# A change to a kernel

A Trainium2 kernel in raw Bass. Each change is traced through the code before it is run; then its result is given, and at the end why.

## The inputs

From the reference program:

~~~python
D_MODEL = 1024
BATCH = 1
SEQ = 1024
DEPTH = 2
DEC_BATCH = 8
DEC_SEQ = 1
PAST_LEN = 2048
PAGE_SIZE = 128
N_AB = (DEPTH + 1) // 2
N_C = DEPTH // 2
D_A = D_MODEL // 2
DK_A = 128
H_A = D_A // DK_A
DV_A = D_A // H_A
CHUNK_A = 64
D_B = D_MODEL // 2
HD_B = 64
H_B = D_B // HD_B
N_KV_B = 2
REP_B = H_B // N_KV_B
CMP_BLOCK = 32
CMP_STRIDE = 16
CMP_HIDDEN = 2 * HD_B
SEL_BLOCK = 64
N_SEL = 16
N_LOCAL = 2
WINDOW = 512
WIN_BLOCK = 128
QB_SEL = 64
D_C = D_MODEL
CHUNK_C = 128
G_C = 8
GC_DIM = D_C // G_C
D_FF = 4 * D_MODEL
A_COLS = 4 * D_A
KV_COLS = 2 * N_KV_B * HD_B
B_COLS = D_B + 3 * KV_COLS + 3 * H_B
AB_COLS = A_COLS + B_COLS
ATT_SCALE = HD_B ** -0.5
EPS = 1e-6
BIG = 1e6
kernel_name = "hgrn2_nsa_gmlp_hybrid_step"
_drawn_inputs = setup_inputs
def setup_inputs(seed: int = 0) -> dict:
    key = jax.random.key(seed)
    ks = jax.random.split(key, 32)
    nrm = lambda k, shape, scale: jax.random.normal(k, shape, jnp.float32) * scale
    n_pages = PAST_LEN // PAGE_SIZE
    n_pool = (DEC_BATCH * n_pages * 5) // 4
    w_buf = min(WINDOW, PAST_LEN)
    page_table = jax.random.permutation(ks[0], n_pool)[:DEC_BATCH * n_pages].reshape(DEC_BATCH, n_pages).astype(jnp.int32)
    return {
        "x_prompt": nrm(ks[1], (BATCH, SEQ, D_MODEL), 1.0),
        "x_sample": nrm(ks[2], (DEC_BATCH, DEC_SEQ, D_MODEL), 1.0),
        "cache_cmp_kv": nrm(ks[3], (N_AB, n_pool, PAGE_SIZE, 2, N_KV_B, HD_B), 1.0),
        "cache_sel_kv": nrm(ks[4], (N_AB, n_pool, PAGE_SIZE, 2, N_KV_B, HD_B), 1.0),
        "state_win_kv": nrm(ks[5], (N_AB, DEC_BATCH, w_buf, 2, N_KV_B, HD_B), 1.0),
        "state_hgrn": nrm(ks[6], (N_AB, DEC_BATCH, H_A, DK_A, DV_A), 0.5),
        "page_table": page_table,
        "norm_mix": 1.0 + nrm(ks[7], (DEPTH, D_MODEL), 0.1),
        "norm_ffn": 1.0 + nrm(ks[8], (DEPTH, D_MODEL), 0.1),
        "norm_final": 1.0 + nrm(ks[9], (D_MODEL,), 0.1),
        "w_in_ab": nrm(ks[10], (N_AB, D_MODEL, AB_COLS), D_MODEL ** -0.5),
        "w_out_ab": nrm(ks[11], (N_AB, D_A + D_B, D_MODEL), (D_A + D_B) ** -0.5),
        "hgrn_lower_bounds": nrm(ks[12], (N_AB, D_A), 0.5),
        "hgrn_norm": 1.0 + nrm(ks[13], (N_AB, DV_A), 0.1),
        "cmp_pe": nrm(ks[14], (N_AB, 2, CMP_BLOCK, HD_B), 0.1),
        "cmp_w1": nrm(ks[15], (N_AB, 2, CMP_BLOCK * HD_B, CMP_HIDDEN), (CMP_BLOCK * HD_B) ** -0.5),
        "cmp_w2": nrm(ks[16], (N_AB, 2, CMP_HIDDEN, HD_B), CMP_HIDDEN ** -0.5),
        "w_in_c": nrm(ks[17], (N_C, D_MODEL, 2 * D_C), D_MODEL ** -0.5),
        "ln_c_g": 1.0 + nrm(ks[18], (N_C, D_C), 0.1),
        "ln_c_b": nrm(ks[19], (N_C, D_C), 0.1),
        "w_s": nrm(ks[20], (N_C, G_C, CHUNK_C, CHUNK_C), CHUNK_C ** -0.5),
        "b_s": 1.0 + nrm(ks[21], (N_C, G_C, CHUNK_C), 0.1),
        "w_out_c": nrm(ks[22], (N_C, D_C, D_MODEL), D_C ** -0.5),
        "w_ffn1": nrm(ks[23], (DEPTH, D_MODEL, D_FF), D_MODEL ** -0.5),
        "w_ffn2": nrm(ks[24], (DEPTH, D_FF, D_MODEL), D_FF ** -0.5),
    }
def setup_inputs(seed=0):
    import zlib
    import numpy as np
    out = dict(_drawn_inputs(seed))
    spreads = {}
    factors = {}
    for name, (base, spread) in spreads.items():
        noise = np.random.default_rng([zlib.crc32(name.encode()), seed]).standard_normal(out[name].shape)
        drawn = base * np.exp(spread * noise) if base else spread * noise
        out[name] = __import__('jax').numpy.asarray(drawn.astype(out[name].dtype))
    for name, factor in factors.items():
        out[name] = (out[name] * factor).astype(out[name].dtype)
    return out
~~~

## The kernel

This version passes the check below. Parts that the changes do not touch are left out, as marked.

~~~python
from contextlib import ExitStack
import concourse.bass as bass
from concourse import mybir
F32 = mybir.dt.float32
F32R = mybir.dt.float32r
BF16 = mybir.dt.bfloat16
I32 = mybir.dt.int32
U8 = mybir.dt.uint8
ALU = mybir.AluOpType
ACT = mybir.ActivationFunctionType
AX = mybir.AxisListType
P = 128
D = 1024
SEQ = 1024
NB = 8
T = SEQ + NB
TC = T // 3
KT = D // P
NT = SEQ // P
# ... lines 20 to 23 left out
NCMP_P = 63
# ... lines 25 to 29 left out
def build(nc, x_prompt, x_sample, cache_cmp, cache_sel, state_win, state_hgrn, page_table,
# ... lines 31 to 35 left out
    with ctx:
        A = KT * T * 4
        base = (nc.sbuf_base + 31) // 32 * 32
        R_H = base
        R_X = R_H + A
        R_W = R_X + 2 * A
        R_G = R_W + 2 * 4 * UNIT + 4 * 8 * UNIT
        R_C = R_G + 2 * A
        def at(name, off, shape, dt=F32):
            return nc.alloc_sbuf_tensor_at(name, shape, dt, offset=off)
# ... lines 46 to 57 left out
        psum = ctx.enter_context(nc.psum_tensor("psum", [P, 8, 512], F32))
# ... lines 59 to 76 left out
        xhi = at("xhi", R_X, [P, KT, T], F32R)
        xlo = at("xlo", R_X + A, [P, KT, T], F32R)
# ... lines 79 to 111 left out
        uT = at("uT", R_G, [P, KT, T])
        vC = at("vC", R_G + A, [P, NT, D])
        lng = at("lng", R_H, [P, D])
        lnb = at("lnb", R_H + 4096, [P, D])
        ws_raw = at("ws_raw", R_H + 8192, [P, 8, P])
        wsT = at("wsT", R_H + 12288, [P, 8, P])
        bsb = at("bsb", R_H + 16384, [P, 8, P])
        vCs = at("vCs", R_H + 20480, [NB, D])
        ws00 = at("ws00", R_H + 24576, [NB, 8])
        i8w = at("i8w", R_H + 24608, [NB, 8, NB])
        vstat = at("vstat", R_H + 24864, [P, 9, 2, 6])
        vagg = at("vagg", R_H + 25760, [P, 9, 4])
        hg = at("hg", R_X, [P, KT, T])
        ytok = at("ytok", R_X + A, [P, NT, D])
        ytok_s = at("ytok_s", R_W, [NB, D])
        s_const = sem("const_ready")
        s_gain = sem("gains_landed")
        X_PARTS = ((0, 2), (2, 5), (5, KT))
        s_x = [sem(f"tokens_landed_or_hidden_spilled{part}") for part in range(3)]
        s_xT = sem("token_transposes")
# ... lines 132 to 135 left out
        unit_done = sem("unit_done")
# ... lines 137 to 146 left out
        x_free = sem("operand_tile_free")
# ... lines 148 to 151 left out
        dve_c = sem("dve_chain")
# ... lines 153 to 155 left out
        def link(eng, ins):
            s, k = (dve_c, "dve") if eng == "dve" else (act_c, "act")
            chain[k] += 1
            ins.then_inc(s, 1)
            return s, chain[k]
# ... lines 161 to 164 left out
        phases = {}
# ... lines 166 to 169 left out
        for name, n in (("ab_t", 16), ("ab_n", 10), ("ab_out", 8), ("ffn0", 2), ("c_v", 8), ("c_u", 8), ("c_out", 8), ("ffn1", 2)):
            plan(name, n)
        def wcols(w, c0, width):
            return w.rearrange("(k p) n -> p k n", p=P)[:, :, c0:c0 + width]
        def sp_units(sp, first, sources, rows=8):
# ... lines 175 to 184 left out
        def sp_ffn(sp, layer, first):
            w1 = w_ffn1[layer].rearrange("(k p) n -> p k n", p=P)
            w2 = w_ffn2[layer].rearrange("(k p) n -> p k n", p=P)
            def fast_unit(u):
                if u <= 2:
                    if u == 1:
                        sp.wait_ge(w_ready, first + 2)
                    else:
                        sp.wait_ge(unit_done, first - 1)
# ... lines 194 to 225 left out
            def part_back(x):
                c, o = divmod(x, 7)
                slot = x % 6
# ... lines 229 to 239 left out
                sp.dma_start(part_raw[slot][:, :, :], a_spill[o].rearrange("p (h t) -> p h t", h=2) if c == 7 else b_spill[c, o])\
# ... lines 241 to 317 left out
        def pool_out(pool, layer, first):
# ... lines 319 to 358 left out
            if layer:
# ... lines 360 to 364 left out
                pool.wait_ge(v_pool, pool_at(layer, "scaled"))
                pool.tensor_tensor(row, row, hT[:, KT - 1, :], ALU.add).then_inc(v_pool, 1)
        def pool_split(pool, first, count):
            def unit(u, o):
                s, r = u % 4, u % 2
                pool.wait_ge(w_landed[r], o * 8 + 16 * (u // 2 + 1))
                if u >= 4:
                    pool.wait_ge(unit_done, o + (u - 3))
                raw = wraw[:, r, :]
                pool.tensor_tensor(whl[:, s, 0, :], raw, zeroc[:, 0:1].to_broadcast([P, UNIT]),
                                   ALU.add).then_inc(w_hi, 1)
                pool.wait_ge(w_hi, o + (u + 1))
                pool.tensor_tensor(whl[:, s, 1, :], raw, whl[:, s, 0, :].bitcast(F32),
                                   ALU.subtract).then_inc(w_ready, 1)
            start = first
            while start < min(4, first + count):
                unit(start, 0)
                start += 1
            n = (first + count - start) // 4
            if n:
                with pool.Fori(0, n) as i:
                    for j in range(4):
                        unit(start + j, i * 4)
# ... lines 388 to 395 stand in the diff
                    w = whl[:, slot, wh, k * stride + c0:k * stride + c0 + P]
                    for c in range(3):
                        last = pe.matmul(psum[:, 3 * bset + c, 0:TC], w,
                                         rhs[ah][:, k0 + k, c * TC:(c + 1) * TC],
                                         start=(k == 0 and n == 0), stop=(k == kn - 1 and n == 2))
                if release and k < kn - 1:
                    last.then_inc(release, 1)
            last.then_inc(inc, 1)
# ... lines 404 to 411 left out
        def t_product_pair(pe, slot, rhs, inc, tiles, inside, freed=None, passes=PASSES, halves=False):
# ... lines 413 to 416 left out
            for k, b in steps:
                if b == 0:
                    if k in inside:
                        inside[k]()
                    pe.wait_ge(tiles[0], tiles[1] + (k + 1))
# ... lines 422 to 425 left out
                for n, (wh, ah) in enumerate(passes):
                    for c in range(3):
                        last = pe.matmul(bank_of(3 * b + c), whl[:, slot + b, wh, k * P:(k + 1) * P],
                                         cut(rhs[ah], k, c),
                                         start=(k == 0 and n == 0), stop=(k == KT - 1 and n == 2))
                if k == KT - 1:
                    last.then_inc(inc, 1)
        def n_product(pe, slot, bank, tile, inc, n_inc):
            lo, m = tile * P, (P if tile < NT else NB)
            for k in range(KT):
                for n, (wh, ah) in enumerate(PASSES):
                    w = whl[:, slot:slot + 2, wh, k * P:(k + 1) * P]
                    last = pe.matmul(psum[0:m, bank, 0:256].rearrange("m (a b) -> m a b", a=2),
                                     (xhi, xlo)[ah][:, k, lo:lo + m], w,
                                     start=(k == 0 and n == 0), stop=(k == KT - 1 and n == 2))
            last.then_inc(inc, n_inc)
        def n_products_by_k(pe, slot, inc, tiles, inside):
            for k, t0, t1 in [(k, t0, t0 + 3) for t0 in (0, 3) for k in range(4)] + [(k, 0, 6) for k in range(4, KT)]:
                if k == 5:
                    inside()
                pe.wait_ge(tiles[0], tiles[1] + (k + 1))
                if k == 0:
                    pe.wait_ge(f_h, 7 + t0 // 3 + F0)
                for t in range(t0, t1):
                    for n, (wh, ah) in enumerate(PASSES):
                        last = pe.matmul(psum[:, t, 0:256].rearrange("m (a b) -> m a b", a=2),
                                         (xhi, xlo)[ah][:, k, t * P:(t + 1) * P],
                                         whl[:, slot:slot + 2, wh, k * P:(k + 1) * P],
                                         start=(k == 0 and n == 0), stop=(k == KT - 1 and n == 2))
                    if k == KT - 1:
                        last.then_inc(inc, 1)
        def act_high(act, n, h_wait, x_free, k0=0, k1=KT):
            for k in range(k0, k1):
                h_wait(act, k)
                if k == 0 and x_free:
                    act.wait_ge(unit_done, x_free)
                act.activation(xhi[:, k, :], hT[:, k, :], ACT.Copy, scale=gains[:, n, k:k + 1]).then_inc(n_hi, 1)
        def act_high_behind(act, n, h_wait, last_unit):
# ... lines 464 to 470 stand in the diff
        def dve_low(dve, n, k):
            dve.wait_ge(n_hi, 8 * n + k + 1)
            dve.scalar_tensor_tensor(xlo[:, k, :], hT[:, k, :], gains[:, n, k:k + 1], xhi[:, k, :].bitcast(F32),
                                     ALU.mult, ALU.subtract).then_inc(n_lo, 1)
        def norm_tiles(n):
            return (acc, sqb) if n == 2 else (acc_mlp, sqb_mlp)
        def act_squares(act, n, k0, k1, h_wait):
            for k in range(k0, k1):
# ... lines 479 to 485 left out
        def pool_adds(pool, n, k0, k1):
            for k in range(k0, k1):
# ... lines 488 to 492 left out
        def pool_norm_units(pool, n, first):
            pool_adds(pool, n, 1, 5)
            pool_split(pool, first, 1)
            pool_adds(pool, n, 5, 6)
            pool_split(pool, first + 1, 1)
# ... lines 498 to 517 left out
        def pe_square_sums_sample(pe, layer):
            pe.wait_ge(n_acc, 7 * (2 * layer + 1))
            pe.matmul(psum[:, 6, 0:NB], ones[:, :], acc_mlp[:, SEQ:T], start=True, stop=True).then_inc(n_ss, 1)
# ... lines 521 to 525 left out
        def dve_factor_sample(dve, layer, dst):
            dve.wait_ge(n_ss, layer + 1)
            dve.tensor_scalar(dst[:, SEQ:T], psum[:, 6, 0:NB], 1.0 / D, EPS, ALU.mult, ALU.add).then_inc(n_ms, 1)
        def dve_factor_squared(dve, layer, dst):
            dve.wait_ge(n_sum, 2 * layer + 1)
            dve.tensor_scalar(dst[:, 0:SEQ].rearrange("p (a t) -> p a t", a=2), psum[:, 6:8, :], 1.0 / D, EPS,
# ... lines 532 to 542 left out
        def act_spread(act, i, dst):
            act.wait_ge(n_b, 2 * i + 1)
            act.activation(dst[:, 0:SEQ].rearrange("p (a t) -> p a t", a=2), psum[:, 6:8, :], ACT.Copy).then_inc(n_R0, 1)
            act.wait_ge(n_b, 2 * i + 2)
            act.activation(dst[:, SEQ:T], psum[:, 6, 0:NB], ACT.Copy).then_inc(n_R, 1)
# ... lines 548 to 583 left out
        def act_mlp():
# ... lines 585 to 587 left out
            for u in range(1, 16):
                for i in range(4 if u == 1 else 0, 7):
                    order += {0: [f"copy1_{u}"], 2: [f"relu_{u}", f"square_{u}"], 3: [f"copy5_{u}"]}.get(i, [])
# ... lines 591 to 601 left out
        def dve_mlp():
# ... lines 603 to 611 left out
            for j in range(49):
# ... lines 613 to 616 left out
                order += {47: ["g49", "g50"], 48: ["g52"]}.get(j, [f"g{j + 2}"])
# ... lines 618 to 623 left out
        def pool_mlp():
            order = [f"{u}.{x}" for u in range(1, 16) for x in (POOL_UNIT if u > 1 else POOL_FIRST)]
            order += [f"c{c}.{x}" for c in range(7) for x in POOL_OUT]
            return order + [f"plain{q}" for q in range(8)] + ["scaled", "with_residual"]
# ... lines 628 to 635 left out
        def fast_weights(first, u, i, x):
            place_ = (7 * (u - 1) + i) % 6
            slot = (first + (3, 0, 1)[place_ // 2]) % 4
            off = 512 * (place_ % 2)
            return whl[:, slot, x, off:off + 512].rearrange("p (k m) -> p k m", k=4)
# ... lines 641 to 656 left out
        def out_block(first, c, i, g):
            if i == 4:
                return second_sum(g)
            k0, odd = {0: (0, 0), 1: (2, 1), 2: (2, 0), 3: (0, 1), 5: (2, 0), 6: (0, 0)}[i]
            return out_raw(first, c, g)[:, :, :].rearrange("p k (a b m) -> p k a b m", a=2, b=2)[:, k0:k0 + 2, :, odd, :]
        def out_entry(c, i, g):
            return 14 * c + 2 * ORDER.index(i) + g
        def ring_place(first, n, x):
            n = 2 if n == 105 else (n + 3) % 6
            slot = (first + (3, 0, 1)[n // 2]) % 4
            off = 512 * (n % 2)
            return whl[:, slot, x, off:off + 512]
# ... lines 669 to 703 left out
        def fast_operand(i, x):
            if i in (0, 2, 5):
                k0, h = ((0, 0), None, (4, 0), None, None, (4, 1))[i]
# ... lines 707 to 801 left out
        def act_ffn(act, layer, first, behind=None):
            gain = gains[:, 2 * layer + 1, :]
            def high(u, i):
                if u > 15:
                    return
                raw = raw_unit(first, u)
                x = (raw[:, 0:4, 0:P], raw[:, 4:8, P:2 * P], raw[:, 4:8, 0:P], raw[:, 4:8, P:2 * P],
                     raw[:, 0:4, 0:P], raw[:, 4:8, 0:P], raw[:, 0:4, P:2 * P])[i]
                n = 7 * (u - 1) + i
                if i < 3:
                    act.wait_ge(m_rows[(u - 1) % 2], CACHE_ROWS[(u - 1) % 2] + 16 * ((16 if u % 2 else 15) * layer + (u - 1) // 2 + 1))
                else:
                    act.wait_ge(v_pool, pool_at(layer, f"{u}." + ("s1", "s2", "s4", "s3")[i - 3]))
                if n < 6:
                    act.wait_ge(unit_done, first + n // 2)
                else:
                    act.wait_ge(v_done, 309 * layer + n - 5)
                act.activation(fast_weights(first, u, i, 0), x, ACT.Copy).then_inc(sA, 1)
            def sums_high(x, after):
                act.wait_ge(sD, dve_at(layer, after))
                act.activation(shi[:, x, :, :], ssum[:, x, :, :], ACT.Copy).then_inc(sA, 1)
            def first_relu(m):
                act.wait_ge(unit_done, first + 2)
# ... lines 825 to 838 left out
            def out_high(n):
# ... lines 840 to 856 left out
                act.activation(out_weights(first, n, 0), x, ACT.Copy).then_inc(sA, 1)
            def part_high(x):
                act.wait_ge(s_wr[x % 4], part_landed(layer, x))
                act.activation(part_hi[x % 6][:, :, :], part_raw[x % 6][:, :, :], ACT.Copy).then_inc(sA, 1)
            for k in range(4):
                act.activation(ssum[:, S_T1, k, :], hT[:, k, 0:HT], ACT.Copy, scale=gain[:, k:k + 1]).then_inc(sA, 1)
# ... lines 863 to 868 left out
            for k in range(4):
                act.activation(ssum[:, S_T3, k, :], hT[:, k, HT:T], ACT.Copy, scale=gain[:, k:k + 1]).then_inc(sA, 1)
            high(1, 2)
            def copy_first(u):
# ... lines 873 to 875 left out
                act.activation(quarters(copy1), two_banks(banks_of(u)[0]), ACT.Copy).then_inc(sA, 1)
# ... lines 877 to 882 left out
            def copy_fourth(u):
# ... lines 884 to 886 left out
                act.activation(quarters(copy5), two_banks(banks_of(u)[3]), ACT.Copy).then_inc(sA, 1)
# ... lines 888 to 893 left out
            high(1, 4)
# ... lines 895 to 897 left out
            high(1, 5)
            copy_fourth(1)
            high(1, 6)
            for i in range(3):
                high(2, i)
            for u in range(1, 16):
                for i in range(4 if u == 1 else 0, 7):
# ... lines 905 to 911 left out
                    high(ahead // 7 + 1, ahead % 7)
# ... lines 913 to 933 left out
        def dve_ffn(dve, layer, first, behind=None):
# ... lines 935 to 937 left out
            def operand_sum(x, k0, dst, minus):
                for k in range(4):
                    dve.scalar_tensor_tensor(ssum[:, dst, k, :], x[:, k, :], gain[:, k0 + k:k0 + k + 1], ssum[:, minus, k, :],
# ... lines 941 to 1024 left out
            for j in range(49):
# ... lines 1026 to 1038 left out
                for x in {47: (49, 50), 48: (52,)}.get(j, (j + 2,)):
# ... lines 1040 to 1066 left out
        c_vn = sem("gmlp_v_normed")
        c_st = sem("gmlp_stats")
        c_sd = sem("gmlp_std")
        c_us = sem("gmlp_u_scaled")
        c_u = sem("gmlp_u_gelu")
        c_mix = sem("gmlp_mixed")
        c_y = sem("gmlp_y")
        c_hi = sem("gmlp_hi")
        c_lo = sem("gmlp_lo")
        c_res = sem("gmlp_residual")
        c_mw = sem("gmlp_mix_weights_ready")
        def sp_gmlp(sp):
# ... lines 1079 to 1085 left out
            sp.dma_start(bsb[:, :, :].rearrange("p g t -> p (g t)"),
# ... lines 1087 to 1093 left out
            pool.affine_select(out=ws_raw[:, :, :], in_=ws_raw[:, :, :], compare_op=ALU.is_ge, fill=0.0,
                               base=0, pattern=[[0, 8], [-1, P]], channel_multiplier=1)\
                .then_inc(c_tril, 1)
        def pool_gmlp_low(pool):
            for g in range(8):
# ... lines 1099 to 1105 stand in the diff
                if pair == 0:
                    n_products_by_k(pe, u % 4, part_done, (n_lo, 8 * 2), lambda: pe_sums(pe, 2))
                if pair == 1:
                    pe_spread(pe, 1)
                for t in range(0 if pair else 6, NT + 1):
# ... lines 1111 to 1115 left out
                    n_product(pe, u % 4, n % 6, t, part_done if t < NT else unit_done,
                              1 if t < NT else 2)
            for k in range(KT):
# ... lines 1119 to 1123 left out
                                            ws_raw[:, g, :], ident[:, :])
                    last.then_inc(c_wT, 1)
                u = phases["c_u"] + k
                pe.wait_ge(w_ready, u + 1)
                if k < 2:
# ... lines 1129 to 1153 stand in the diff
                          x_free if n == KT - 1 else None)
        def act_gmlp(act):
            act_std(act, 2)
            for pair in range(4):
                u = phases["c_v"] + 2 * pair
                for t in range(NT + 1):
                    n = pair * 9 + t
                    cols = slice(256 * pair, 256 * pair + 256)
                    if t < NT:
# ... lines 1163 to 1165 left out
                        act.activation(vC[:, t, cols], psum[:, n % 6, 0:256], ACT.Gelu_apprx_tanh,
                                       scale=rstd[:, 2, t:t + 1]).then_inc(c_v, 1)
                    else:
                        act.wait_ge(unit_done, u + 2)
                        act.wait_ge(s_spill, 16 * 6)
                        act.activation(vCs[:, cols], psum[0:NB, n % 6, 0:256], ACT.Gelu_apprx_tanh,
# ... lines 1172 to 1186 stand in the diff
                if k == 0:
                    dve.wait_ge(n_R, 3)
                dve.tensor_tensor(thirds(uT[:, k, :]), pset(k % 2), thirds(uT[:, KT - 1, :]), ALU.mult).then_inc(c_us, 1)
            dve_rstd(dve, 2)
            dve.wait_ge(s_spill, 16 * 6)
            s, v = link("dve", dve.memset(vagg[:, :, :], 1.0))
            dve.wait_ge(s, v)
            for t in range(NT + 1):
                m = P if t < NT else NB
                src = vC[:, t, :] if t < NT else vCs[:, :]
# ... lines 1197 to 1201 left out
            scaled(0)
            dve.wait_ge(c_sd, 1)
            dve.wait_ge(c_in, 16 * 5)
            for g in range(8):
                dve.tensor_scalar(i8w[:, g, :], ident[0:NB, 0:NB], ws00[:, g:g + 1], None, ALU.mult)\
                    .then_inc(c_mw, 1)
            s, v = link("dve", dve.reciprocal(vagg[:, :, 3], vagg[:, :, 2]))
            dve.wait_ge(s, v)
            for t in range(NT + 1):
                m = P if t < NT else NB
                src = vC[:, t, :] if t < NT else vCs[:, :]
# ... lines 1213 to 1215 left out
                s, v = link("dve", dve.tensor_tensor(src, src, lng[0:m, :], ALU.mult))
                dve.wait_ge(s, v)
                dve.tensor_tensor(src, src, lnb[0:m, :], ALU.add).then_inc(c_vn, 1)
                if t % 2 == 1:
                    scaled((t + 1) // 2)
# ... lines 1221 to 1236 stand in the diff
                dve.tensor_tensor(u3, u3, mixed, ALU.mult).then_inc(c_y, 1)
                dve.wait_ge(c_y, g + 1)
            for n in range(KT):
                if n == KT - 1:
# ... lines 1241 to 1243 left out
                dve.wait_ge(unit_done, phases["c_out"] + n + 1)
# ... lines 1245 to 1292 left out
        def sp_ab(sp):
# ... lines 1294 to 1308 left out
            for x in range(3):
                sp.wait_ge(a_v, 9 * (x + 2))
                cols = slice(256 * x, 256 * x + 256)
                sp.dma_start(kvs[0:SEQ, cols].rearrange("(i p) c -> p i c", p=P), kvst[:, :, :]).then_inc(a_st, 16)
                sp.dma_start(kvs[SEQ:T, cols], kvst_s[:, :]).then_inc(a_st, 16)
# ... lines 1314 to 1322 left out
        def pe_ab(pe):
# ... lines 1324 to 1330 left out
            t_product_pair(pe, 0, (xhi, xlo), unit_done, (n_lo, 0), inside, passes=((0, 0), (1, 0), (0, 1)))
            for u in range(2, 16):
                pe.wait_ge(w_ready, u + 1)
                pe.wait_ge(a_ps, u - 1)
                t_product(pe, u % 4, u % 2, (xhi, xlo), 0, KT, P, 0, unit_done)
            pe.wait_ge(a_wgs, 4)
            pe.wait_ge(a_ps, 15)
            for k in range(KT):
                for n in range(2):
                    for c in range(3):
                        last = pe.matmul(psum[0:56, c, 0:TC], wgs[:, k, :], (xhi, xlo)[n][:, k, c * TC:(c + 1) * TC],
                                         start=(k == 0 and n == 0), stop=(k == KT - 1 and n == 1))
            last.then_inc(a_g, 1)
            for pair in range(5):
# ... lines 1345 to 1348 left out
                for t in range(NT + 1):
# ... lines 1350 to 1362 left out
                    n_product(pe, u % 4, (n + 4) % 6, t, part_done if t < NT else unit_done,
                              1 if t < NT else 2)
        def act_ab(act):
# ... lines 1366 to 1374 left out
            act.activation(thirds(gateT[:, :]), psum[0:56, 0:3, 0:TC], ACT.Copy).then_inc(a_gs, 1)
# ... lines 1376 to 1401 left out
        def dve_ab(dve):
# ... lines 1403 to 1405 left out
            for u in range(16):
                kind, j = u // 4, u % 4
                dve.wait_ge(unit_done, u + 1)
# ... lines 1409 to 1425 left out
            for pair in range(5):
                u = phases["ab_n"] + 2 * pair
                for t in range(NT + 1):
# ... lines 1429 to 1435 left out
                    else:
                        dve.wait_ge(unit_done, u + 2)
# ... lines 1438 to 1605 left out
        def pool_mid(pool):
# ... lines 1607 to 1611 left out
            pool.wait_ge(unit_done, AB_END)
# ... lines 1613 to 1632 left out
        def dve_mid(dve):
# ... lines 1634 to 1681 left out
            def joined(x):
# ... lines 1683 to 1690 left out
                for z in range(2):
                    own_ = psum[:, 2 + k, 128 * z:128 * z + 128].rearrange("p (g m) -> p g m", g=2)[:, :, 0:n]
                    dst = hid[:, k, :, :].rearrange("p g (m z) -> p z g m", z=2)[:, z, :, 0:min(n, 64)]
                    ins = dve.tensor_tensor(dst, own_, p2s[:, :, 0:n], ALU.add)
# ... lines 1695 to 1723 left out
            dve.wait_ge(unit_done, AB_END)
            dve.tensor_scalar(kE[:, :, SEQ:T], fT[:, :, SEQ:T], -1.0, 1.0, ALU.mult, ALU.add).then_inc(g_k0, 1)
# ... lines 1726 to 1753 left out
            dve.scalar_tensor_tensor(gT[:, :, SEQ:T], oss[:, 0, :].rearrange("p (h b) -> p h b", h=NH), hgain,
                                     gT[:, :, SEQ:T], ALU.mult, ALU.mult).then_inc(g_ys, 1)
# ... lines 1756 to 1789 left out
        def act_mid(act):
            def pairs(x, part=slice(0, 4)):
                c, k = divmod(x, 2)
                for gi, half, g in half_groups(x)[part]:
# ... lines 1794 to 1802 left out
                    act.activation(dst, src, ACT.Copy).then_inc(m_xp, 1)
            def gelu(x):
                c, k = divmod(x, 2)
                n = NCMP_P if c == 0 else NCMP_S
                if x < JOINED:
                    act.wait_ge(m_h, x + 1)
                    w = NCMP_P + 2 if c == 0 else NCMP_S
                    src = psum[:, 2 + k, 0:2 * w].rearrange("p (g n) -> p g n", g=2)[:, :, 0:n]
                else:
                    act.wait_ge(m_hp, x - JOINED + 1)
                    src = hid[:, k, :, 0:n]
                if c == 0:
                    s, v = link("act", act.activation(hbias[:, k:k + 1], psum[:, 2 + k, 64:65], ACT.Copy))
                    act.wait_ge(s, v)
                elif x < JOINED:
                    act.wait_ge(m_o, c)
                act.activation(hid[:, k, :, 0:n], src, ACT.Gelu_apprx_tanh, bias=hbias[:, k:k + 1]).then_inc(m_hg, 1)
            def keys(c):
# ... lines 1821 to 1823 left out
                act.activation(kbT[:, :, :].rearrange("p h t -> p (h t)"), psum[:, 5, :], ACT.Copy).then_inc(g_kev, 1)
            def high(c):
                act.wait_ge(g_y, c + 1)
                t = slice(c * P, (c + 1) * P)
                act.activation(xhi[:, 0:NH, t], gT[:, :, t], ACT.Copy).then_inc(g_hi, 1)
# ... lines 1829 to 1847 left out
            act.wait_ge(unit_done, AB_END)
# ... lines 1849 to 1854 left out
            for k in range(2):
                for s in range(2):
                    act.activation(xq[k][:, :, :].rearrange("p g (e n) -> p g e n", e=8)[:, :, :, 64 + s],
                                   psum[:, 4, 16 * k + 8 * s:16 * k + 8 * s + 8].unsqueeze(1).to_broadcast([P, 2, 8]),
                                   ACT.Copy).then_inc(m_pv, 1)
# ... lines 1860 to 1863 left out
            for l in range(2, LEVELS):
# ... lines 1865 to 1872 left out
                if l == 6:
# ... lines 1874 to 1877 left out
                    act.activation(hv[64:P, :, :, 64:P], av[64:P, :, :, :], ACT.Copy).then_inc(g_ha, 1)
                    act.activation(hv[0:64, :, :, 0:64], av[0:64, :, :, :], ACT.Copy).then_inc(g_ha, 1)
# ... lines 1880 to 1918 left out
            act.activation(xhi[:, 0:NH, SEQ:T], gT[:, :, SEQ:T], ACT.Copy).then_inc(g_hi, 1)
# ... lines 1920 to 2103 left out
        def sp_mid(sp):
# ... lines 2105 to 2110 left out
            sp.wait_ge(unit_done, AB_END)
            sp.wait_ge(a_st, 64 * 3)
            for e in range(2):
                sp.dma_start(rows[:, 0, :, 256 * e:256 * e + 256],
                             kvs[0:SEQ, 0:256].rearrange("(m p e) c -> e p m c", p=P, e=2)[e]).then_inc(m_rowp, 16)
# ... lines 2116 to 2130 left out
            sp.dma_start(kvp[:, :, :], kvs[0:SEQ, 256:768].rearrange("(i p) c -> p i c", p=P)).then_inc(p_kv, 16)
            sp.dma_start(kvnew[:, :], kvs[SEQ:T, :]).then_inc(m_kn, 16)
# ... lines 2133 to 2220 left out
        def act_keys(act):
            for n in range(8):
# ... lines 2223 to 2225 left out
                act.activation(kh[:, bg, c], psum[:, 5 + n % 3, :], ACT.Copy).then_inc(p_kd, 1)
# ... lines 2227 to 2248 left out
        def act_queries(act, i, first, end):
# ... lines 2250 to 2253 left out
            for q, high, low in query_parts(i)[first:end]:
                act.activation(high, q, ACT.Copy).then_inc(p_qh, 1)
        def dve_queries(dve, i, first, end):
            dve.wait_ge(p_qh, 2 * i + end)
            for q, high, low in query_parts(i)[first:end]:
                dve.tensor_tensor(low, q, high.bitcast(F32), ALU.subtract).then_inc(p_ql, 1)
        def pe_nsa(pe):
# ... lines 2261 to 2264 left out
            def scores(n):
# ... lines 2266 to 2274 left out
                if kind == "c":
# ... lines 2276 to 2280 left out
                    for h in range(HB):
                        r = slice(64 * (h % 2), 64 * (h % 2) + 64)
                        c0 = (h // 2) * NCMP_P
# ... lines 2284 to 2302 left out
                for b0 in range(0, nb, 4):
# ... lines 2304 to 2313 left out
                    if diag_:
                        c0 = (nb - 1 - b0) * P
# ... lines 2316 to 2348 left out
            def values(n):
# ... lines 2350 to 2363 left out
                else:
                    lo = 0 if kind == "s" else max(0, i - 4)
                    c0 = (128 if kind == "s" else 384) + 64 * (h // 4)
# ... lines 2367 to 2400 left out
        def act_nsa(act):
# ... lines 2402 to 2421 left out
            def evacuate(n):
                kind, i, h = jobs[n]
                if kind == "t":
                    act.wait_ge(p_T, banks_done(n))
                    act.activation(xhi[:, 4:8, i * P:(i + 1) * P],
                                   psum[:, 4 + first_bank[n] % 2, :].rearrange("p (u t) -> p u t", u=4),
                                   ACT.Copy).then_inc(p_ea, 1)
# ... lines 2429 to 2460 left out
        def dve_nsa(dve):
# ... lines 2462 to 2485 left out
            def low_half(n):
                kind, i, h = jobs[n]
                dve.wait_ge(p_ea, banks_done(n))
                dve.tensor_tensor(xlo[:, 4:8, i * P:(i + 1) * P],
                                  psum[:, 4 + first_bank[n] % 2, :].rearrange("p (u t) -> p u t", u=4),
                                  xhi[:, 4:8, i * P:(i + 1) * P].bitcast(F32), ALU.subtract).then_inc(p_tl, 1)
# ... lines 2492 to 2605 left out
        kn = at("kn", R_H + 18016, [P, NB])
# ... lines 2607 to 2753 left out
        def act_sample_step(act, x, bank):
            act.wait_ge(p_T, step_done(x))
            if x == 0:
                act.activation(qs[:, :], psum[0:NB, bank, :], ACT.Copy).then_inc(p_ea, 1)
            elif x == 1:
                act.activation(kn[:, :], psum[:, bank, 0:NB], ACT.Copy).then_inc(p_ea, 1)
            elif x == 2:
                act.activation(qm[:, :, :].rearrange("p b r -> p (b r)"), psum[:, bank, :], ACT.Copy).then_inc(p_ea, 1)
            elif x == 3:
                act.activation(pcs[:, :], psum[0:R, bank, 0:NCMP_S], ACT.Copy).then_inc(p_ea, 1)
            elif x == 4:
                act.wait_ge(sD, DVE_S["pgz"])
                act.activation(pg[:, 1:1 + NCMP_S], psum[0:R, bank, 0:NCMP_S], ACT.Copy).then_inc(p_ea, 1)
            else:
                act.activation(ptc[0:NCMP_S, :], psum[0:NCMP_S, bank, 0:R], ACT.Copy).then_inc(p_ea, 1)
# ... lines 2769 to 2812 left out
        def dve_new_key(dve):
# ... lines 2814 to 2819 left out
            dve.tensor_scalar(knz[:, :, 1], kn[:, :], -1.0, None, ALU.mult).then_inc(sD, 1)
# ... lines 2821 to 2867 left out
        def pe_sample(pe):
# ... lines 2869 to 2954 left out
            for g in range(2):
                for r in range(4):
                    a, z = slice(64 * g, 64 * g + 64), 64 * (r % 2)
                    c0 = (r // 2) * NB
# ... lines 2959 to 2965 left out
        def first_out_unit(pe, c, k0, k1):
# ... lines 2967 to 2974 left out
            if c == 2 and k1 == KT:
                last.then_inc(unit_done, 1)
        def act_key_copy(act, p, i):
# ... lines 2978 to 2980 left out
            act.activation(keys_tile(p)[:, i, :], psum[:, key_bank(p, i), :], ACT.Copy).then_inc(sA, 1)
# ... lines 2982 to 3006 left out
        def dve_sample(dve):
            def step(ins):
# ... lines 3009 to 3072 left out
            step(dve.tensor_tensor(rowd[:, :, :], rows1[:, 0, :].unsqueeze(1).to_broadcast([2, 5, 32]), nms, ALU.subtract))
            dve.wait_ge(sP, PE_S[f"V{LAST}"])
            step(dve.tensor_copy(osel[:, 1, :], psum[:, 3, 0:P]))
# ... lines 3076 to 3080 left out
            step(dve.tensor_tensor(rown[:, :, :], rowd[:, :, :], rows1[:, 2, :].unsqueeze(1).to_broadcast([2, 5, 32]),
                                   ALU.mult))
            dve.wait_ge(sP, PE_S["wc"])
            step(dve.tensor_tensor(wsel[:, :, :], e32[:, :].unsqueeze(1).to_broadcast([P, 2, 32]),
                                   psum[:, 6, 320:322].unsqueeze(2).to_broadcast([P, 2, 32]), ALU.mult))
            step(dve.tensor_tensor(pnT[:, :].rearrange("b (y q x) -> b y q x", y=2, q=4),
# ... lines 3087 to 3091 left out
            step(dve.tensor_copy(osb[:, :], psum[:, 7, 256:256 + R]))
            dve.wait_ge(sA, ACT_S["hi"])
            step(dve.tensor_tensor(xlo[:, 4:8, SEQ:T].rearrange("p (g v) b -> p g v b", g=2),
                                   psum[:, 6:8, 0:2 * NB].rearrange("p g (v b) -> p g v b", v=2),
                                   xhi[:, 4:8, SEQ:T].bitcast(F32).rearrange("p (g v) b -> p g v b", g=2),
                                   ALU.subtract))
        o_res = sem("ab_residual")
        def pe_about(pe):
            for n in range(1, KT):
# ... lines 3101 to 3104 left out
                t_product(pe, u % 4, n % 2, (xhi, xlo), 0, KT, P, 0, unit_done, None, x_free if n == KT - 1 else None)
        EARLY = 4
        def dve_about(dve):
            for n in range(KT):
# ... lines 3109 to 3112 left out
                dve.wait_ge(unit_done, phases["ab_out"] + n + 1)
# ... lines 3114 to 3126 left out
        def pe_columns(pe, k):
            for part, (k0, k1) in enumerate(X_PARTS):
                if k == k0:
# ... lines 3130 to 3142 left out
        def dve_first(dve):
# ... lines 3144 to 3147 left out
            dve.tensor_copy(hT[:, :, SEQ:T], psum[:, 7, 64:64 + KT * NB].rearrange("p (k b) -> p k b", k=KT))\
# ... lines 3149 to 3174 left out
        def y_cols(t):
            return (slice(t * P, (t + 1) * P), P) if t < NT else (slice(SEQ, T), NB)
# ... lines 3177 to 3181 left out
        def pe_last(pe):
            def back(s, k0, k1):
                t = Y_ORDER[s]
                c, m = y_cols(t)
                for k in range(k0, k1):
# ... lines 3187 to 3242 left out
        def _(sp):
            for part, (k0, k1) in enumerate(X_PARTS):
# ... lines 3245 to 3252 left out
                c = slice(P * k0, P * k1)
# ... lines 3254 to 3266 left out
            sp_ffn(sp, 0, phases["ffn0"])
            units = [wcols(w_in_c[0], D + P * j, P) for j in range(8)]
            sp_units(sp, phases["c_v"], units[:4])
            sp_gmlp(sp)
            sp_units(sp, phases["c_v"] + 4, units[4:])
            sp_units(sp, phases["c_u"], [wcols(w_in_c[0], P * j, P) for j in range(8)])
            units = [wcols(w_out_c[0], P * j, P) for j in range(8)]
            sp_units(sp, phases["c_out"], units[:4])
            sp.wait_ge(c_mix, 8)
            sp.wait_ge(c_y, 8)
            store(sp, chunk_v_sample.rearrange("a b c d -> (a b c) d"), vCs[:, :])
            sp.wait_ge(s_out, stores[0])
            sp_reload(sp)
            sp_units(sp, phases["c_out"] + 4, units[4:])
            sp_ffn(sp, 1, phases["ffn1"])
            sp_gain_rows(sp)
            for s, t in enumerate(Y_ORDER):
# ... lines 3284 to 3292 left out
        def _(pool):
# ... lines 3294 to 3310 left out
            pool_split(pool, phases["ab_t"], 2)
            pool_split(pool, phases["ab_t"] + 2, 2)
            pool_masks(pool)
            pool_split(pool, phases["ab_t"] + 4, 22)
# ... lines 3315 to 3317 left out
            pool_split(pool, phases["ab_out"], 1)
            pool.wait_ge(sP, PE_S["base"])
            pool_split(pool, phases["ab_out"] + 1, 2)
            pool.wait_ge(sP, PE_S[f"V{place('s6')}"])
            pool_split(pool, phases["ab_out"] + 3, 5)
# ... lines 3323 to 3326 left out
            pool_split(pool, u, 1)
            pool.wait_ge(v_done, tile_done(0, 2))
            pool_split(pool, u + 1, 1)
            pool_adds(pool, 2, 1, 8)
            pool.wait_ge(v_done, tile_done(0, 7))
# ... lines 3332 to 3340 stand in the diff
        @block.scalar
        def _(act):
            act.dma_start(xtok_s[:, :], x_sample.rearrange("b a d -> (b a) d")).then_inc(s_gain, 16)
            for n, g in enumerate((norm_mix[0], norm_ffn[0], norm_mix[1], norm_ffn[1])):
                act.dma_start(small_rows[n * KT:(n + 1) * KT, :], g.rearrange("(k p) -> k p", p=P))\
# ... lines 3346 to 3363 left out
            act_high_behind(act, 3, h_c, phases["c_out"] + 8)
# ... lines 3365 to 3422 left out
~~~

## The check

Each version is built for the chip and then run in the instruction-level simulator with its race detector on. The run must end, and the outputs must be finite and agree with the reference within bounds. A version can fail by a data race, a semaphore race, a deadlock, NaN or inf, wrong values, a read of memory that it has not written, or a refusal by the build. The simulator fills memory that was never written with NaN and refuses most reads of bytes that still belong to an earlier tile. The race detector takes semaphore waits and drains, with what follows from them, as order. Queue order serves between TensorE's matmuls and transposes, except in the row-tile case below; on another engine it does not order a compute instruction's write after an earlier compute instruction's read, whatever the distance. It also counts as data races, when nothing orders them, two engines on one PSUM bank and 32-partition quadrant, reads included; two matmuls from different row tiles of one tiling mode into one bank and quadrant; and two Pool instructions in which different Q7 cores both read or both write the same 16 partitions, the cores being counted from each operand's start partition. A wait on an engine's compute instruction covers its earlier compute instructions. Most reads of SBUF or PSUM bytes last written under another tensor's name are refused, padding included.

## Change 1, to the kernel above

~~~diff
--- before.py
+++ after.py
@@ -388,8 +388,10 @@
             for u in range(start + 4 * n, first + count):
                 unit(u, 0)
         PASSES = ((0, 0), (0, 1), (1, 0))
-        def t_product(pe, slot, bset, rhs, k0, kn, stride, c0, inc, tiles=None, release=None):
+        def t_product(pe, slot, bset, rhs, k0, kn, stride, c0, inc, tiles=None, release=None, between=None):
             for k in range(kn):
+                if between and k in between:
+                    between[k]()
                 if tiles:
                     pe.wait_ge(tiles[0], tiles[1] + (k + 1))
                 for n, (wh, ah) in enumerate(PASSES):
@@ -464,7 +466,7 @@
             for k in range(KT):
                 h_wait(act, k)
                 if k < KT - 1:
-                    act.wait_ge(x_free, (KT - 1) * (n // 2) + k + 1)
+                    act.wait_ge(x_free, (KT - 1) * (n - 1) + k + 1)
                 else:
                     act.wait_ge(unit_done, last_unit)
                 act.activation(xhi[:, k, :], hT[:, k, :], ACT.Copy, scale=gains[:, n, k:k + 1]).then_inc(n_hi, 1)
@@ -1099,7 +1101,16 @@
                 pool.wait_ge(c_hi, g + 1)
                 pool.tensor_tensor(xlo[:, g, :], uT[:, g, :], xhi[:, g, :].bitcast(F32), ALU.subtract)\
                     .then_inc(c_lo, 1)
+        def mixed_sample(g):
+            return psum[:, 0, 400 + NB * g:400 + NB * (g + 1)]
         def pe_gmlp(pe):
+            def mix(g):
+                if g:
+                    pe.wait_ge(c_y, g)
+                for c in range(NT):
+                    last = pe.matmul(psum[:, 6 + c // 4, (c % 4) * P:(c % 4 + 1) * P],
+                                     vC[:, c, g * P:(g + 1) * P], wsT[:, g, :], start=True, stop=True)
+                last.then_inc(c_mix, 1)
             for pair in range(4):
                 u = phases["c_v"] + 2 * pair
                 pe.wait_ge(w_ready, u + 2)
@@ -1129,25 +1140,19 @@
                     pe.wait_ge(c_v, 36)
                 else:
                     pe.wait_ge(c_us, k - 1)
-                t_product(pe, u % 4, k % 2, (xhi, xlo), 0, KT, P, 0, unit_done)
-            pe.wait_ge(c_vn, 9)
-            pe.wait_ge(c_mw, 9)
-            for g in range(8):
-                s = 3 * (g % 2)
-                if g < 2:
-                    pe.wait_ge(c_us, 7 + g)
-                else:
-                    pe.wait_ge(c_y, g - 1)
-                for c in range(NT):
-                    pe.matmul(psum[:, s + c // 4, (c % 4) * P:(c % 4 + 1) * P],
-                              vC[:, c, g * P:(g + 1) * P], wsT[:, g, :], start=True, stop=True)
-                pe.matmul(psum[:, s + 2, 0:NB], vCs[:, g * P:(g + 1) * P], i8w[:, g, :],
-                          start=True, stop=True).then_inc(c_mix, 1)
+                if k == KT - 2:
+                    pe.wait_ge(c_vn, 9)
+                    pe.wait_ge(c_mw, 9)
+                    for g in range(8):
+                        pe.matmul(mixed_sample(g), vCs[:, g * P:(g + 1) * P], i8w[:, g, :], start=True, stop=True)
+                mixes = {KT - 2: ((0, 0), (2, 1), (4, 2), (6, 3)), KT - 1: ((0, 4), (2, 5), (4, 6), (6, 7))}.get(k, ())
+                t_product(pe, u % 4, k % 2, (xhi, xlo), 0, KT, P, 0, unit_done, None, x_free if k == KT - 1 else None,
+                          {step: lambda g=g: mix(g) for step, g in mixes})
             for n in range(KT):
                 u = phases["c_out"] + n
                 pe.wait_ge(w_ready, u + 1)
                 if n < 2:
-                    pe.wait_ge(c_y, 7 + n)
+                    pe.wait_ge(c_us, 7 + n)
                 else:
                     pe.wait_ge(c_res, n - 1)
                 t_product(pe, u % 4, n % 2, (xhi, xlo), 0, KT, P, 0, unit_done, (c_lo, 0) if n == 0 else None,
@@ -1172,15 +1177,26 @@
                                        scale=rstd[0:NB, 2, NT:NT + 1]).then_inc(c_v, 1)
                         if pair == 0:
                             act_spread(act, 1, uT[:, KT - 1, :])
-            for k in range(KT):
+            def gelu(k):
                 act.wait_ge(c_us, k + 1)
                 act.activation(uT[:, k, :], uT[:, k, :], ACT.Gelu_apprx_tanh).then_inc(c_u, 1)
+            def high(g):
+                act.wait_ge(c_y, g + 1)
+                if g < KT - 1:
+                    act.wait_ge(x_free, KT - 1 + g + 1)
+                else:
+                    act.wait_ge(unit_done, phases["c_u"] + KT)
+                act.activation(xhi[:, g, :], uT[:, g, :], ACT.Copy).then_inc(c_hi, 1)
+            for k in range(KT - 1):
+                gelu(k)
                 if k == 0:
                     act.wait_ge(c_st, 9)
                     act.activation(vagg[:, :, 2], vagg[:, :, 1], ACT.Sqrt, bias=epsc[:, 0:1]).then_inc(c_sd, 1)
-            for g in range(8):
-                act.wait_ge(c_y, g + 1)
-                act.activation(xhi[:, g, :], uT[:, g, :], ACT.Copy).then_inc(c_hi, 1)
+            for g in range(6):
+                high(g)
+            gelu(KT - 1)
+            high(6)
+            high(7)
         def dve_gmlp(dve):
             def scaled(k):
                 dve.wait_ge(unit_done, phases["c_u"] + k + 1)
@@ -1221,16 +1237,16 @@
             dve.wait_ge(c_wT, 1)
             dve.tensor_copy(wsT[:, :, :].rearrange("p (a g) t -> p a (g t)", a=2), psum[:, 6:8, :])\
                 .then_inc(c_mw, 1)
-            for k in range(5, KT):
-                scaled(k)
+            scaled(5)
             for g in range(8):
-                b = 3 * (g % 2)
+                if g in (4, 7):
+                    scaled({4: 6, 7: 7}[g])
                 dve.wait_ge(c_mix, g + 1)
                 dve.wait_ge(c_u, g + 1)
-                mixed = psum[:, b:b + 2, :].rearrange("p a (c t) -> p (a c) t", c=4)
+                mixed = psum[:, 6:8, :].rearrange("p a (c t) -> p (a c) t", c=4)
                 s, v = link("dve", dve.tensor_tensor(mixed, mixed, bsb[:, g:g + 1, :].to_broadcast([P, NT, P]), ALU.add))
                 dve.wait_ge(s, v)
-                s, v = link("dve", dve.scalar_tensor_tensor(uT[:, g, SEQ:T], psum[:, b + 2, 0:NB], bsb[:, g, 0:1],
+                s, v = link("dve", dve.scalar_tensor_tensor(uT[:, g, SEQ:T], mixed_sample(g), bsb[:, g, 0:1],
                                                             uT[:, g, SEQ:T], ALU.add, ALU.mult))
                 dve.wait_ge(s, v)
                 u3 = uT[:, g, 0:SEQ].rearrange("p (c t) -> p c t", t=P)
@@ -3332,9 +3348,9 @@
             pool_split(pool, u + 2, 1)
             pool_split(pool, u + 3, 5)
             pool_gmlp(pool)
-            pool_split(pool, phases["c_u"], 12)
+            pool_split(pool, phases["c_u"], 10)
             pool_gmlp_low(pool)
-            pool_split(pool, phases["c_out"] + 4, 4)
+            pool_split(pool, phases["c_out"] + 2, 6)
             pool_norm_units(pool, 3, phases["ffn1"])
             pool_fast(pool, 1, phases["ffn1"])
             pool_out(pool, 1, phases["ffn1"])
~~~

### Trace

1. The hunks in order.
- H1: `t_product` gains `between`, a callback run before step k.
- H2: the `x_free` target in `act_high_behind` becomes `7*(n-1)+k+1`.
- H3: `mixed_sample(g)` is `psum[:, 0, 400+8g:408+8g]`, bank 0. `mix(g)` writes banks 6 and 7, waits on `c_y >= g` and increments `c_mix`.
- H4: the sample matmuls move before c_u unit k=6. `mix(0..3)` runs inside unit 6 and `mix(4..7)` inside unit 7. Unit 7 releases `x_free`. The old mix loop goes. c_out units 0 and 1 wait on `c_us >= 7+n` instead of `c_y`.
- H5: ScalarE runs `gelu(0..6)`, `high(0..5)`, `gelu(7)`, `high(6)`, `high(7)`. `high` adds waits on `x_free` and `unit_done`.
- H6: `scaled(6)` and `scaled(7)` move into the g loop, `mixed` is banks 6:8, and the sample read uses `mixed_sample(g)`.
- H7: Pool splits 10 units, runs `pool_gmlp_low`, then splits 6.

2. `x_free` counts. Each releasing product adds 7 (`k < kn - 1`). The order is now ab_out 1..7, c_u unit 7 8..14, c_out unit 7 15..21.
- `high(g)` waits for `KT - 1 + g + 1` = 8+g, which is step g of c_u unit 7.
- The printed call with n=3 waits for 15+k, which matches.
- For n=1 both formulas give k+1. For n=2 the old target was 8+k and the new one is also 8+k; no such call is printed.
- The counts agree.

3. Banks of the c_u products. `t_product(pe, u % 4, k % 2, ...)` writes `psum[:, 3 * bset + c, 0:TC]` with TC = 1032/3 = 344. Even k uses banks 0, 1, 2 and odd k uses banks 3, 4, 5. Unit 6 therefore accumulates in bank 0, columns 0:344, in 24 matmuls over steps 0..7. `mixed_sample` sits in the same bank, columns 400..463, on all 128 partitions. The columns are disjoint and end below 512.

4. Written-bits in bank 0. The eight sample matmuls each carry `start=True` and all come before unit 6's first matmul. The Trainium skill, "PSUM — Partial Sum Buffer", states that a first matmul clears the bits and leaves the data. The values in columns 400..463 therefore survive unit 6's `start=(k == 0 and n == 0)`. `mix` starts only in banks 6 and 7 and does not disturb the open groups in banks 0..5. The values hold.

5. Sample matmuls against the earlier reader of bank 0. `scaled(4)` reads `pset(0)` and raises `c_us` to 5. For k=6 the PE runs `pe.wait_ge(c_us, k - 1)` = 5 before the new block. `c_vn >= 9` covers `vCs`, and `c_mw >= 9` covers `i8w` and `wsT` (8 + 1 increments). These waits close the question.

6. VectorE's sample read against unit 6. Does anything keep `mixed_sample(0)` away from unit 6's matmuls into bank 0? The PE order in unit 6 is `mix(0)`, steps 0 and 1, `mix(1)`, steps 2 and 3, `mix(2)`, steps 4 and 5, `mix(3)`, steps 6 and 7.
- At g=0, VectorE has waited on `unit_done` for unit 5 (`scaled(5)`), `c_mix >= 1`, `c_u >= 1` and its own chain. It then reads `psum[:, 0, 400:408]`.
- `c_mix >= 1` orders the read after `mix(0)` only. `c_u >= 1` follows from unit 0.
- On the PE, step 0 follows `mix(0)` with no wait, since `tiles` is None. It writes `psum[:, 0, 0:344]` three times, and step 1 does the same.
- The PE's next wait, `c_y >= 1` in `mix(1)`, comes after steps 0 and 1.
- So the read is ordered neither before nor after those matmuls. Two engines are on bank 0 in all four quadrants. The PSUM page cited in step 4 says disjoint columns of one bank and quadrant still collide, and the check counts this as a race.
- In the old code the sample product lay in bank `s + 2`, where no product was open during the mixes.
- This is a data race, present on every schedule.

7. The later trips.
- For g=1, the read follows `mix(1)`, and steps 2 and 3 write bank 0 before `c_y >= 2`. It is the same race.
- g=2 races with steps 4 and 5, and g=3 with steps 6 and 7.
- For g=4..7, unit 7 writes banks 3..5, so bank 0 is free of that product.
- c_out unit 0 writes bank 0 after `c_us >= 7` and, at step k, `c_lo >= k+1`. Its step 0 is not ordered against the read for g=7: unit 7 ends after `c_y >= 7`, which covers only g=6. This is a further, later race.

8. Banks 6 and 7. `mix(0)` follows the `wsT` copy out of `psum[:, 6:8, :]` through `c_mw >= 9`. `mix(g)` waits on `c_y >= g`, raised by the last VectorE instruction of g-1, which reads `mixed`. VectorE waits on `c_mix >= g+1`. One bank pair alternates safely.

9. Is there a cycle of waits?
- Unit 6: `mix(3)` needs `c_y >= 3`. That needs `gelu(2)` and so `c_us >= 3`, already raised.
- VectorE's g=4 runs `scaled(6)`, which waits for unit 6. Unit 6 ends once `c_y >= 3`.
- `gelu(6)` follows `scaled(6)`. `mix(4)` needs `c_y >= 4`. `mix(7)` needs `c_y >= 7`, and so `gelu(6)`, which comes before every `high`.
- `high(5)` needs `x_free >= 13`, step 5 of unit 7, which comes before `mix(7)`.
- `gelu(7)` needs `scaled(7)`, which waits for unit 7. Unit 7 needs nothing from `high`.
- Pool: the ten units end at c_out+1, whose slot wait `unit_done >= u-3` is met by c_u unit 5. `pool_gmlp_low` needs `c_hi`, which does not depend on c_out. Units c_out+2..7 follow, so the total is 16 as before.
- SP issues `units[:4]` of c_out, and the later ones may wait for Pool through lines of `sp_units` that are left out. `c_mix` and `c_y` reach 8 without SP.
- No cycle shows in the printed lines.

10. `uT[:, KT - 1, :]` is the factor for `scaled`. `scaled(7)` still comes last and overwrites it after `scaled(6)` and the `c_y` waits between them. The `xlo[:, g, :]` write follows `c_hi >= g+1`, which follows step g's release. Waits removed with the old loop: `c_vn` and `c_mw` moved to k=6, `c_us >= 7, 8` moved to c_out, and `c_y >= g-1` became `c_y >= g`. All operands are the same kind as before, with one PSUM input per VectorE instruction.

11. Weighing. The build has nothing new to refuse, the counts agree, and no deadlock appears. The first fault is the one in step 6: VectorE's read of `mixed_sample(0)` in bank 0 is unordered against unit 6's matmuls at steps 0 and 1 into the same bank. It needs no particular timing. The c_out overlap in step 7 comes later and is of the same kind. The forecast is a PSUM bank conflict reported as a data race.

Verdict before the run: it fails with a data race (chance of passing: 3 in 100).

### Result

The version failed with a data race.

~~~text
PsumBankConflict: PSUM bank conflict (core 0): DVE READ(psum) and the earlier PE WRITE(psum) both use PSUM bank 0, partitions 0-31, and nothing orders them: the earlier instruction is PE instruction #13952 and engine DVE is only synchronized with PE instructions through #13936.
Prior Instruction I-29367 :  PE Matmult out=[dt.float32@psum_set:[[4096, 128], [1, 344]]] in=[dt.float32r@xhi_61_set+1032:[[8256, 128], [1, 344]], dt.float32r@whl_64_set+5248:[[8192, 128], [1, 128]]] start_tensor_calc=False stop_tensor_calc=False tile_size=(128, 128) tile_position=(0, 0) 
Current Instruction I-12243 : DVE TensorScalarPtr wait:S[dve_chain]>=302 out=[dt.float32@uT_110_set+1024:[[8256, 128], [1, 8]]] in=[dt.float32@psum_set+400:[[4096, 128], [1, 8]], dt.float32@bsb_116_set:[[1024, 128], [1, 1]], dt.float32@uT_110_set+1024:[[8256, 128], [1, 8]]] op0=AluOpType.add reverse0=False op1=AluOpType.mult reverse1=False apply_transpose=False is_tensor_scalar_addr=False is_scalar_tensor_tensor=True is_tensor_tensor_scan=False negate_second_output=False  update:S[dve_chain]++1
~~~

## Trying a fix

Step 6 found this. PE #13952 is the sixteenth matmul after #13936, the last of `mix(0)`: step 1 of unit 6, pass (1, 0), bank 0. DVE reads `psum+400` at g=0, ordered only through #13936. A repair must empty the sample columns before unit 6 starts; that also closes step 7.

~~~diff
--- before.py
+++ after.py
@@ -1145,5 +1145,7 @@
                     pe.wait_ge(c_mw, 9)
                     for g in range(8):
-                        pe.matmul(mixed_sample(g), vCs[:, g * P:(g + 1) * P], i8w[:, g, :], start=True, stop=True)
+                        last = pe.matmul(mixed_sample(g), vCs[:, g * P:(g + 1) * P], i8w[:, g, :], start=True, stop=True)
+                    last.then_inc(c_wT, 1)
+                    pe.wait_ge(c_mw, 10)
                 mixes = {KT - 2: ((0, 0), (2, 1), (4, 2), (6, 3)), KT - 1: ((0, 4), (2, 5), (4, 6), (6, 7))}.get(k, ())
                 t_product(pe, u % 4, k % 2, (xhi, xlo), 0, KT, P, 0, unit_done, None, x_free if k == KT - 1 else None,
@@ -1239,4 +1241,8 @@
                 .then_inc(c_mw, 1)
             scaled(5)
+            samples = vstat[:, :, :, :].rearrange("p t a s -> p (t a s)")
+            dve.wait_ge(c_wT, 2)
+            dve.tensor_copy(samples[:, 0:8 * NB], psum[:, 0, 400:400 + 8 * NB]).then_inc(c_mw, 1)
+            dve.wait_ge(c_mw, 10)
             for g in range(8):
                 if g in (4, 7):
@@ -1247,5 +1253,5 @@
                 s, v = link("dve", dve.tensor_tensor(mixed, mixed, bsb[:, g:g + 1, :].to_broadcast([P, NT, P]), ALU.add))
                 dve.wait_ge(s, v)
-                s, v = link("dve", dve.scalar_tensor_tensor(uT[:, g, SEQ:T], mixed_sample(g), bsb[:, g, 0:1],
+                s, v = link("dve", dve.scalar_tensor_tensor(uT[:, g, SEQ:T], samples[:, NB * g:NB * (g + 1)], bsb[:, g, 0:1],
                                                             uT[:, g, SEQ:T], ALU.add, ALU.mult))
                 dve.wait_ge(s, v)
~~~

One VectorE copy moves the 64 sample columns into `vstat`, whose 108 floats per partition are dead once `c_sd` has followed `c_st >= 9`. PE waits for that copy before unit 6, so bank 0 has no later sample reader. `scaled(5)` needs only unit 5, so no cycle arises. The new counts 2 and 10 rest on `c_wT` being raised once and `c_mw` nine times before, which is likely although some lines are left out. Chance of passing: 85 in 100.

The patched version passed the check.

The run confirms that copying the sample products out of bank 0 before unit 6 removes the conflict; the patched version was not run on a chip. It cures the fault. It gives up an overlap: unit 6 now waits for `scaled(5)` and the copy, and `mix(0)`, which writes only banks 6 and 7, could precede `pe.wait_ge(c_mw, 10)`. The forecast guessed the counts of `c_wT` and `c_mw`; that `vstat` is dead also rests on left-out lines. The try's "must" is too strong: a repair could also keep each sample product in a bank that the running unit does not write, with waits that end the reads before that bank's next product.

## Why change 1 failed

The rule is in the message and in the Trainium skill, "PSUM — Partial Sum Buffer": two engines on one bank and quadrant collide even on disjoint columns. A chip can raise `PSUM_COLLISION` and read wrong data. The passing kernel before the change read bank `s + 2` after all c_u products had ended, with `c_mix` ordering the read after the matmuls and `c_y` ordering the next write to that bank after the read.

The trace in hindsight. Step 6 decided it, and the run bears it out. Step 10's "which follows step g's release" is false for g=7: step 7 raises no `x_free`, and `high(7)` waits on `unit_done` of unit 7 instead, which orders the write as well. Step 9 rested on left-out `sp_units` lines, and step 2's count on the three printed `x_free` releases being the only ones; the patched version keeps that order and ends in the simulator. The second fault in step 7, c_out unit 0 against the g=7 read, was not reached by the failing run and is absent from the patched version, which reads the samples from `vstat`.

To carry over. When a small matmul result is parked in spare columns of a PSUM bank, list every matmul into that bank and its quadrants after the last one that the reader's waits cover and before TensorE's wait that covers the read. Disjoint columns of one bank and quadrant give no protection.
